# A change to a kernel

A Trainium2 kernel in Tile. Each change is traced through the code before it is run; then its result is given, and at the end why.

## The inputs

From the reference program:

~~~python
D_MODEL = 1024
BATCH = 1
SEQ = 512
DEPTH = 1
CTX_LEN = 256
GRID_W = 64
W_BRANCH = D_MODEL
N_BRANCH = 3
LRU_BLOCKS = 8
LRU_BW = W_BRANCH // LRU_BLOCKS
LRU_C = 8.0
CONV_W = 4
DIFF_HEAD_DIM = 64
DIFF_V_DIM = 2 * DIFF_HEAD_DIM
DIFF_HEADS = W_BRANCH // DIFF_V_DIM
SGU_GROUPS = 8
CHUNK = 128
Q_BLOCK = 128
ROPE_BASE = 10000.0
LN_EPS = 1e-5
RMS_EPS = 1e-5
D_IN = 9 * W_BRANCH + N_BRANCH * D_MODEL
SPLIT_POINTS = tuple(W_BRANCH * i for i in range(1, 10))
f32 = jnp.float32
kernel_name = "hybrid_rglru_diffattn_sgu_diffusion_block"
_first_inputs = setup_inputs
_narrow_inputs = setup_inputs
~~~

The reference program's inputs, by name, type and shape:

~~~text
x: float32 [1, 512, 1024]
c: float32 [1, 1024]
ctx: float32 [1, 256, 1024]
c_ctx: float32 [1024]
w_ada: float32 [1, 1024, 3072]
b_ada: float32 [1, 3072]
w_in: float32 [1, 1024, 12288]
b_in: float32 [1, 12288]
conv_w: float32 [1, 4, 1024]
conv_b: float32 [1, 1024]
lru_wa: float32 [1, 2, 8, 128, 128]
lru_ba: float32 [1, 2, 1024]
lru_wx: float32 [1, 2, 8, 128, 128]
lru_bx: float32 [1, 2, 1024]
lru_lambda: float32 [1, 2, 1024]
diff_lambda: float32 [1, 4, 64]
diff_norm_g: float32 [1, 128]
sgu_ln_g: float32 [1, 1024]
sgu_ln_b: float32 [1, 1024]
sgu_w: float32 [1, 8, 128, 128]
sgu_b: float32 [1, 8, 128]
w_branch: float32 [1, 3, 1024, 1024]
w_out: float32 [1, 1024, 1024]
ln_g: float32 [1, 1024]
ln_b: float32 [1, 1024]
~~~

## The kernel

This version passes the check below. Parts that the changes do not touch are left out, as marked.

~~~python
from contextlib import ExitStack
import numpy as np
import concourse.bass as bass
import concourse.tile as tile
from concourse import mybir
from concourse.masks import make_identity
from concourse._compat import with_exitstack
F32 = mybir.dt.float32
F32R = mybir.dt.float32r
AF = mybir.ActivationFunctionType
ALU = mybir.AluOpType
PSUM = bass.MemoryType.PSUM
P = 128
D = 1024
KT = 8
T = 512
TC = 256
TA = T + TC
H = 8
CW = 256
ALPHA = 2.0 ** 0.25
EPS = 1e-5
@with_exitstack
def block_kernel(ctx, tc, x, c, cctx_in, c_ctx, w_ada, b_ada, w_in, b_in, conv_w, conv_b,
# ... lines 25 to 28 left out
    V, S, G, PE = nc.vector, nc.scalar, nc.gpsimd, nc.tensor
    def f(ap):
        return ap.bitcast(F32)
    ctx.enter_context(tc.manual_schedule())
    cp = ctx.enter_context(tc.tile_pool(name="cp", bufs=1))
    gp = ctx.enter_context(tc.tile_pool(name="gp", bufs=1))
    wp = ctx.enter_context(tc.tile_pool(name="wp", bufs=2))
    acc = ctx.enter_context(tc.tile_pool(name="acc", bufs=2, space=PSUM))
    big = ctx.enter_context(tc.tile_pool(name="big", bufs=3, space=PSUM))
    def acc_t(name):
        return acc.tile([P, 512], F32, tag="acc", name=name)
    def big_t(name):
        return big.tile([P, 1024], F32, tag="big", name=name)
    def split(dst_h, dst_l, src):
        S.copy(dst_h, src)
        V.tensor_tensor(dst_l, src, f(dst_h), ALU.subtract)
    def mm3(ps, A, B, asl, bsl, first=True, last=True):
        n = len(asl)
        for i in range(n):
            ah, al = A[0][asl[i]], A[1][asl[i]]
            bh, bl = B[0][bsl[i]], B[1][bsl[i]]
            PE.matmul(ps, ah, bh, start=(first and i == 0), stop=False)
            PE.matmul(ps, ah, bl, start=False, stop=False)
            PE.matmul(ps, al, bh, start=False, stop=(last and i == n - 1))
    def proj_cm(ps, W, X, n0, n1, ks=range(KT)):
        mm3(ps, W, X, [np.s_[:, k, :] for k in ks], [np.s_[:, k, n0:n1] for k in ks],
            0 in ks, KT - 1 in ks)
    def proj_tm(ps, X, tt, W, ks=range(KT)):
        mm3(ps, X, W, [np.s_[:, k, tt * P:(tt + 1) * P] for k in ks],
            [np.s_[:, k, :] for k in ks], 0 in ks, KT - 1 in ks)
    reqs, pieces, raws, parts = [], [], {}, {}
    state = {"dma": 0, "conv": 0, "use": 0, "alloc": 0, "lo": G}
    def want(kind, src, c0):
        i = len(reqs)
        reqs.append((kind, src, c0, 1 if kind == "cm" else 2))
        pieces.extend([(i, 0)] if kind == "cm" else [(i, 0), (i, 1)])
    def w_dma():
        if state["dma"] >= len(pieces):
            return
        i, part = pieces[state["dma"]]
        kind, src, c0, _ = reqs[i]
        if kind == "cm":
            raw = wp.tile([P, KT, P], F32, tag="raw", bufs=3, name=f"raw{i}")
            nc.sync.dma_start(raw, src[:, c0:c0 + P].rearrange("(k p) c -> p k c", p=P))
        else:
            raw = wp.tile([P, KT // 2, CW], F32, tag="raw", bufs=3, name=f"raw{i}_{part}")
            nc.sync.dma_start(raw, src[part * 512:part * 512 + 512, c0:c0 + CW]
                              .rearrange("(k p) c -> p k c", p=P))
        raws[state["dma"]] = raw
        state["dma"] += 1
    def w_conv():
        j = state["conv"]
        i, part = pieces[j]
        kind = reqs[i][0]
        if kind == "cm":
            t = wp.tile([P, 2, KT, P], F32R, tag="w", bufs=4, name=f"w{i}")
            parts[i] = (t[:, 0], t[:, 1])
            h, l = parts[i]
        else:
            if part == 0:
                parts[i] = tuple(wp.tile([P, KT, CW], F32R, tag="w", bufs=4, name=f"w{i}{n}")
                                 for n in "hl")
            h, l = (t[:, 4 * part:4 * part + 4] for t in parts[i])
        if part == 0:
            state["alloc"] += reqs[i][3]
        S.copy(h, raws[j])
        state["lo"].tensor_tensor(l, raws[j], f(h), ALU.subtract)
        state["conv"] += 1
        w_dma()
    def pump(n=1):
        for _ in range(n):
            if state["conv"] >= len(pieces):
                return
            i, part = pieces[state["conv"]]
            held = sum(r[3] for r in reqs[:max(state["use"] - 1, 0)])
            if part == 0 and state["alloc"] + reqs[i][3] - held > 4:
                return
            w_conv()
    def w_next():
        i = state["use"]
        state["use"] += 1
        while state["conv"] < len(pieces) and pieces[state["conv"]][0] <= i:
            w_conv()
        return parts[i]
    win = w_in[0]
    def want_qk(h):
        want("cm", win, 3 * D + h * P)
        want("cm", win, 2 * D + h * P)
    def want_v(p):
        want("tm", win, 4 * D + p * CW)
    def want_gb(p):
        want("cm", win, 5 * D + 2 * p * P)
        want("cm", win, 5 * D + (2 * p + 1) * P)
    plan = [[("v0", 0), ("v1", 0), ("gb", 0)], [("qk", 2), ("v0", 1)], [("v1", 1), ("qk", 3)],
            [("qk", 4), ("gb", 1)], [("qk", 5), ("v0", 2)], [("v1", 2), ("qk", 6)],
            [("qk", 7), ("v0", 3)], [("v1", 3), ("gb", 2)]]
    want_qk(0)
    want_qk(1)
    for blk in plan + [[("gb", 3)]]:
        for kind, i in blk:
            {"qk": want_qk, "v0": want_v, "v1": lambda i: None, "gb": want_gb}[kind](i)
    want("cm", win, 0)
    for g in range(8):
        if g < 7:
            want("cm", win, (g + 1) * P)
        want("cm", win, 10 * D + g * P)
        want("cm", w_branch[0, 1], g * P)
    for g in range(8):
        want("cm", win, D + g * P)
    for j in range(4):
        want("tm", win, 7 * D + j * CW)
    for g in range(8):
        want("cm", win, 9 * D + g * P)
        want("cm", w_branch[0, 0], g * P)
    for j in range(4):
        want("tm", win, 6 * D + j * CW)
    for g in range(8):
        want("cm", win, 8 * D + g * P)
    for g in range(8):
        want("cm", win, 11 * D + g * P)
    for g in range(8):
        want("cm", w_branch[0, 2], g * P)
    for j in range(4):
        want("tm", w_out[0], j * CW)
    ident = cp.tile([P, P], F32, name="ident")
    make_identity(nc, ident)
    ones = cp.tile([P, P], F32, name="ones")
    V.memset(ones, 1.0 / P)
    epst = cp.tile([P, 1], F32, name="epst")
    V.memset(epst, EPS)
    tiny = cp.tile([P, 1], F32, name="tiny")
    V.memset(tiny, 2.0 ** -100)
    sc16 = cp.tile([P, 16], F32, name="sc16")
    colA = cp.tile([P, P], F32, name="colA")
    colB = cp.tile([P, P], F32, name="colB")
    colC = cp.tile([P, P], F32, name="colC")
    mods = cp.tile([P, 4, KT], F32, name="mods")
    gcol = cp.tile([P, 1], F32, name="gcol")
    nlam = cp.tile([P, 1], F32, name="nlam")
    n8sp = cp.tile([P, 16], F32, name="n8sp")
    p8sp = cp.tile([P, 16], F32, name="p8sp")
    xh = gp.tile([P, 2, KT, T], F32R, tag="x", name="xhl")
    X = (xh[:, 0], xh[:, 1])
    chl = gp.tile([P, 2, KT, TC], F32R, tag="c", name="chl")
    C = (chl[:, 0], chl[:, 1])
    def bcol(t):
        return colC[:, t:t + 1]
    pre = {}
    with tc.tile_pool(name="hd", bufs=1) as hd:
        rowA = hd.tile([P, P], F32, name="rowA")
        V.memset(rowA, 0.0)
        nc.sync.dma_start(rowA[0:8, :], c[0].rearrange("(k p) -> k p", p=P))
        nc.sync.dma_start(rowA[8:16, :], c_ctx.rearrange("(k p) -> k p", p=P))
        nc.sync.dma_start(rowA[16:40, :], b_ada[0].rearrange("(k p) -> k p", p=P))
        w32 = hd.tile([P, KT, 32], F32, name="w32")
        V.memset(w32, 0.0)
        rowB = hd.tile([P, P], F32, name="rowB")
        rowC = hd.tile([P, P], F32, name="rowC")
        V.memset(rowB, 0.0)
        V.memset(rowC, 0.0)
        xtok = hd.tile([P, 4, D], F32, name="xtok")
        ctok = hd.tile([P, 2, D], F32, name="ctok")
        dl = hd.tile([P, 4, 64], F32, name="dl")
        adaw = {}
        def load_ada(r):
            for c0 in (256 * r, 1024 + 256 * r):
                t = hd.tile([P, KT, 256], F32, tag="ada", bufs=5, name=f"ada{c0}")
                nc.sync.dma_start(t, w_ada[0][:, c0:c0 + 256].rearrange("(k p) c -> p k c", p=P))
                adaw[c0] = t
        for tt in range(4):
            nc.sync.dma_start(xtok[:, tt], x[0, tt * P:(tt + 1) * P, :])
        load_ada(0)
        w_dma()
        w_dma()
        w_dma()
        for tt in range(2):
            nc.sync.dma_start(ctok[:, tt], cctx_in[0, tt * P:(tt + 1) * P, :])
        load_ada(1)
        tb = big_t("tcolA")
        PE.transpose(tb[:, 0:P], rowA, ident)
        V.tensor_copy(colA, tb[:, 0:P])
        sg = hd.tile([P, 16], F32, name="sg16")
        S.activation(sg, colA[:, 0:16], AF.Sigmoid)
        V.tensor_tensor(sc16, sg, colA[:, 0:16], ALU.mult)
        V.tensor_copy(w32[:, :, 0], sc16[:, 0:8])
        V.tensor_copy(w32[:, :, 1], sc16[:, 8:16])
        xT = gp.tile([P, KT, T], F32, tag="h", name="xT")
        cT = hd.tile([P, KT, TC], F32, name="cT")
        def to_cm(tt):
            tb = big_t(f"tx{tt}")
            src = xtok[:, tt] if tt < 4 else ctok[:, tt - 4]
            for k in range(KT):
                PE.transpose(tb[:, k * P:(k + 1) * P], src[:, k * P:(k + 1) * P], ident)
            tbv = tb.rearrange("p (k t) -> p k t", k=KT)
            if tt < 4:
                dst = xT[:, :, tt * P:(tt + 1) * P]
            else:
                dst = cT[:, :, (tt - 4) * P:(tt - 3) * P]
            V.tensor_copy(dst[:, 0:4], tbv[:, 0:4])
            S.copy(dst[:, 4:8], tbv[:, 4:8])
        adas = {}
        def ada_mm(r):
            ps = acc_t(f"ada{r}")
            for k in range(KT):
                for j in range(4):
                    c0 = 256 * r + (1024 if j >= 2 else 0)
                    PE.matmul(ps[32 * j:32 * j + 32, 0:P], w32[:, k, :],
                              adaw[c0][:, k, (j % 2) * P:(j % 2) * P + P],
                              start=(k == 0), stop=(k == KT - 1), tile_position=(0, 32 * j))
            sb = hd.tile([P, P], F32, tag="adas", bufs=2, name=f"adas{r}")
            V.tensor_copy(sb, ps[:, 0:P])
            adas[r] = sb
        def ada_cols(r):
            tp = acc_t(f"adat{r}")
            PE.transpose(tp[:, 0:P], adas[r], ident)
            tv = tp[:, 0:P].rearrange("p (t j i) -> p t j i", t=2, j=2)
            for i in range(2):
                for sc in range(2):
                    o = 16 + 8 * sc + 2 * r
                    V.scalar_tensor_tensor(mods[:, 2 * i + sc, 2 * r:2 * r + 2], tv[:, sc, :, i],
                                           float(sc), colA[:, o:o + 2], op0=ALU.add, op1=ALU.add)
        def modulate(r, i):
            src, dst, n = ((xT, xh, T), (cT, chl, TC))[i]
            ks = (2 * r, 2 * r + 1)
            xms = []
            for k in ks:
                xm = hd.tile([P, n], F32, tag=f"xm{i}", bufs=2, name=f"xm{i}_{k}")
                V.tensor_scalar(xm, src[:, k, :], mods[:, 2 * i + 1, k:k + 1],
                                mods[:, 2 * i, k:k + 1], op0=ALU.mult, op1=ALU.add)
                xms.append(xm)
            for k, xm in zip(ks, xms):
                S.copy(dst[:, 0, k, :], xm)
            for k, xm in zip(ks, xms):
                (V if i == 0 else G).tensor_tensor(dst[:, 1, k, :], xm, f(dst[:, 0, k, :]),
                                                   ALU.subtract)
        for tt in range(4):
            to_cm(tt)
        ada_mm(0)
        w_conv()
        w_conv()
        w_conv()
        ada_cols(0)
        modulate(0, 0)
        to_cm(4)
        to_cm(5)
        modulate(0, 1)
        w_conv()
        state["use"] = 4
        bks = [big_t(f"pre{i}") for i in range(3)]
        for h in range(2):
            pre["k", h], pre["q", h] = bks[h][:, 0:512], bks[h][:, 512:1024]
            pre["kc", h] = bks[2][:, 512 * h:512 * h + TC]
        for r in range(4):
            ks = range(2 * r, 2 * r + 2)
            proj_cm(pre["k", 0], parts[0], X, 0, T, ks)
            if r < 3:
                ada_mm(r + 1)
            proj_cm(pre["q", 0], parts[1], X, 0, T, ks)
            if r < 3:
                ada_cols(r + 1)
                modulate(r + 1, 0)
                modulate(r + 1, 1)
                if r < 2:
                    load_ada(r + 2)
            proj_cm(pre["k", 1], parts[2], X, 0, T, ks)
            proj_cm(pre["q", 1], parts[3], X, 0, T, ks)
            for h in range(2):
                proj_cm(pre["kc", h], parts[2 * h], C, 0, TC, ks)
        bi = b_in[0].rearrange("(k p) -> k p", p=P)
        nc.sync.dma_start(rowC[0:96, :], bi)
        nc.sync.dma_start(rowB[104:105, :], diff_norm_g)
        nc.sync.dma_start(dl, diff_lambda[0].rearrange("r d -> (r d)").partition_broadcast(P))
        nc.sync.dma_start(rowB[72:88, :], lru_lambda[0].rearrange("d (k p) -> (d k) p", p=P))
        nc.sync.dma_start(rowB[0:32, :], conv_w[0].rearrange("j (k p) -> (j k) p", p=P))
        nc.sync.dma_start(rowB[32:40, :], conv_b[0].rearrange("(k p) -> k p", p=P))
        nc.sync.dma_start(rowB[40:56, :], lru_ba[0].rearrange("d (k p) -> (d k) p", p=P))
        nc.sync.dma_start(rowB[56:72, :], lru_bx[0].rearrange("d (k p) -> (d k) p", p=P))
        nc.sync.dma_start(rowB[88:96, :], sgu_b[0])
        tb = acc_t("tcolB")
        PE.transpose(tb[:, 0:P], rowC, ident)
        PE.transpose(tb[:, P:2 * P], rowB, ident)
        V.tensor_copy(colC, tb[:, 0:P])
        V.tensor_copy(colB, tb[:, P:2 * P])
        pr = hd.tile([P, 2, 64], F32, name="pr")
        V.tensor_tensor(pr, dl[:, 0:4:2, :], dl[:, 1:4:2, :], ALU.mult)
        l2 = hd.tile([P, 2], F32, name="l2")
        V.tensor_reduce(l2, pr, mybir.AxisListType.X, ALU.add)
        e2 = hd.tile([P, 2], F32, name="e2")
        S.preload_act_table_set("natural_log_exp_and_others")
        S.activation(e2, l2, AF.Exp)
        V.scalar_tensor_tensor(nlam, e2[:, 1:2], -(0.8 - 0.6), e2[:, 0:1], op0=ALU.add,
                               op1=ALU.subtract)
        V.tensor_scalar(gcol, colB[:, 104:105], 1.0 - (0.8 - 0.6), None, op0=ALU.mult)
    sp16 = {n: cp.tile([P, 16], F32, name="sp" + n) for n in ("ab", "mx", "y", "z", "z2", "q")}
    def softplus():
        lam = colB[:, 72:88]
        ab, mx, y, z, z2, q = (sp16[n] for n in ("ab", "mx", "y", "z", "z2", "q"))
        V.tensor_scalar(ab, lam, -1.0, None, op0=ALU.mult)
        V.tensor_scalar(mx, ab, 0.0, None, op0=ALU.max)
        V.tensor_tensor(ab, ab, lam, ALU.max)
        S.activation(y, ab, AF.Exp, scale=-1.0)
        V.tensor_scalar(z, y, 2.0, None, op0=ALU.add)
        V.reciprocal(z, z)
        V.tensor_tensor(z, z, y, ALU.mult)
        V.tensor_tensor(z2, z, z, ALU.mult)
        V.memset(q, 2.0 / 19)
        for n in range(17, 0, -2):
            V.tensor_tensor(q, q, z2, ALU.mult)
            V.tensor_scalar(q, q, 2.0 / n, None, op0=ALU.add)
        V.tensor_tensor(q, q, z, ALU.mult)
        V.tensor_tensor(q, q, mx, ALU.add)
        V.tensor_scalar(p8sp, q, 8.0, None, op0=ALU.mult)
        V.tensor_scalar(n8sp, q, -8.0, None, op0=ALU.mult)
    ob = gp.tile([P, H, T], F32, tag="h", name="ob")
    shmask = [(i + 16) % 32 for i in range(32)]
    at = tc.alloc_tile_pool(name="at", bufs=1, reuse_waits="tile")
    ropc = at.tile([P, T], F32, name="ropc")
    rops = at.tile([P, T], F32, name="rops")
    nc.sync.dma_start(ropc, rope_c)
    nc.sync.dma_start(rops, rope_s)
    vhl, qds, kds, sbs = {}, {}, {}, {}
    chores = []
    def chore(cost, tag, fn):
        chores.append((cost, tag, fn))
    def drain(budget):
        while chores and budget > 0:
            cost, _, fn = chores.pop(0)
            budget -= cost
            fn()
    def drain_tag(tag):
        while any(t == tag for _, t, _ in chores):
            chores.pop(0)[2]()
    zq = []
    def z_evac(ps, b, name):
        if name in ("k1", "q1"):
            z = ob[:, 6 + (name == "q1"), :]
            S.activation(z, ps, AF.Identity, bias=b)
            return z
        if len(zq) >= 2:
            drain_tag(zq.pop(0))
        z = at.tile([P, T], F32, tag="z", bufs=2, name="z" + name)
        S.activation(z, ps, AF.Identity, bias=b)
        zq.append(name)
        return z
    def rope(z, name):
        t = {}
        def c0():
            t[0] = at.tile([P, T], F32, tag="t1", bufs=1, name="t1" + name)
            V.stream_shuffle(t[0], z, shmask)
        chore(0.6, name, c0)
        chore(0.6, name, lambda: V.tensor_tensor(z, z, ropc, ALU.mult))
        chore(0.6, name, lambda: V.tensor_tensor(t[0], t[0], rops, ALU.mult))
        chore(0.6, name, lambda: V.tensor_tensor(z, z, t[0], ALU.add))
    def q_evac(h, ps):
        n = f"q{h}"
        z = z_evac(ps, bcol(16 + h), n)
        rope(z, n)
        qd = at.tile([P, 4, T], F32R, tag="qd", bufs=2, name="qd" + n)
        qds[h] = qd
        def fin(m):
            a, b = slice(64 * m, 64 * m + 64), slice(64 - 64 * m, 128 - 64 * m)
            V.tensor_scalar(qd[a, 2 * m, :], z[a], 0.125, None, op0=ALU.mult)
            V.scalar_tensor_tensor(qd[a, 2 * m + 1, :], z[a], 0.125, f(qd[a, 2 * m, :]),
                                   op0=ALU.mult, op1=ALU.subtract)
            G.dma_start(qd[b, 2 * m:2 * m + 2, :], qd[a, 2 * m:2 * m + 2, :])
        chore(0.9, n, lambda: fin(0))
        chore(0.9, n, lambda: fin(1))
    def k_split(kd, z, sl, m):
        a, b = slice(64 * m, 64 * m + 64), slice(64 - 64 * m, 128 - 64 * m)
        V.tensor_copy(kd[a, m, sl], z[a])
        V.tensor_tensor(kd[b, m, sl], z[a], f(kd[a, m, sl]), ALU.subtract)
    def k_evac(h, ps):
        n = f"k{h}"
        z = z_evac(ps, bcol(24 + h), n)
        rope(z, n)
        kds[h] = at.tile([P, 2, TA], F32R, tag="kd", bufs=2, name="kd" + n)
        for m in range(2):
            chore(0.9, n, lambda m=m: k_split(kds[h], z, slice(0, T), m))
    def kc_evac(h, ps):
        drain_tag(f"c{h - 1}")
        zc = at.tile([P, TC], F32, tag="zc", bufs=1, name=f"zc{h}")
        S.activation(zc, ps, AF.Identity, bias=bcol(24 + h))
        for m in range(2):
            chore(0.5, f"c{h}", lambda m=m: k_split(kds[h], zc, slice(T, TA), m))
    def v_alloc(p):
        bv = at.tile([P, CW], F32, tag="bv", bufs=1, name=f"bv{p}")
        nc.sync.dma_start(bv, b_in[0, 4 * D + p * CW:4 * D + (p + 1) * CW].partition_broadcast(P))
        for h in (2 * p, 2 * p + 1):
            vhl[h] = (at.tile([P, 6, P], F32R, tag="vh", bufs=3, name=f"vh{h}"),
                      at.tile([P, 6, P], F32R, tag="vl", bufs=3, name=f"vl{h}"))
        vhl["b", p] = bv
    def v_evac(p, tt, ps):
        vt = at.tile([P, CW], F32, tag="vt", bufs=1, name=f"vt{p}_{tt}")
        V.tensor_tensor(vt, ps, vhl["b", p], ALU.add)
        for hh in range(2):
            vh, vl = vhl[2 * p + hh]
            S.copy(vh[:, tt, :], vt[:, hh * P:(hh + 1) * P])
            G.tensor_tensor(vl[:, tt, :], vt[:, hh * P:(hh + 1) * P], f(vh[:, tt, :]),
                            ALU.subtract)
    def v_group(p, W, tt):
        ps = acc_t(f"v{p}_{tt}")
        if tt < 4:
            proj_tm(ps[:, 0:CW], X, tt, W)
        else:
            proj_tm(ps[:, 0:CW], C, tt - 4, W)
        pump()
        v_evac(p, tt, ps[:, 0:CW])
    def ob_gate(h):
        G.tensor_tensor(ob[:, h, :], ob[:, h, :], sbs[h], ALU.mult)
    done = set()
    def units(kind, i):
        W = {}
        if kind == "qk":
            def u0():
                W[0] = w_next()
                ps = acc_t(f"k{i}")
                proj_cm(ps, W[0], X, 0, T)
                pump()
                k_evac(i, ps)
            def u1():
                ps = acc_t(f"kc{i}")
                proj_cm(ps[:, 0:TC], W[0], C, 0, TC)
                pump()
                kc_evac(i, ps[:, 0:TC])
            def u2():
                ps = acc_t(f"q{i}")
                proj_cm(ps, w_next(), X, 0, T)
                pump()
                q_evac(i, ps)
            return [(5.2, u0), (2.6, u1), (5.2, u2)]
        if kind in ("v0", "v1"):
            def mk(tt):
                def u():
                    if tt == 0:
                        vhl["w", i] = w_next()
                        v_alloc(i)
                    v_group(i, vhl["w", i], tt)
                return u
            return [(2.6, mk(tt)) for tt in (range(3) if kind == "v0" else range(3, 6))]
        pss = []
        def g0(hh):
            ps = acc_t(f"gb{i}{hh}")
            proj_cm(ps, w_next(), X, 0, T)
            pump()
            pss.append(ps)
            if hh == 0:
                return
            for j in range(2):
                h = 2 * i + j
                sg = at.tile([P, T], F32, tag="sg", bufs=3, name=f"sgb{h}")
                S.activation(sg, pss[j], AF.Sigmoid, bias=bcol(40 + h))
                V.scalar_tensor_tensor(sg, pss[j], bcol(40 + h), sg, op0=ALU.add, op1=ALU.mult)
                sbs[h] = sg
                if h in done:
                    ob_gate(h)
            S.preload_act_table_set("natural_log_exp_and_others")
        return [(5.2, lambda: g0(0)), (5.2, lambda: g0(1))]
    for h in range(2):
        k_evac(h, pre["k", h])
        q_evac(h, pre["q", h])
        kc_evac(h, pre["kc", h])
        if h == 0:
            drain(99)
    es, sms, wts = {}, {}, {}
    def scores(i):
        h, qt = divmod(i, 4)
        for t in (f"q{h}", f"k{h}", f"c{h}"):
            drain_tag(t)
        qs = slice(qt * P, (qt + 1) * P)
        sps = []
        for m in range(2):
            sp = big_t(f"s{i}_{m}")
            for sl in (slice(0, 512), slice(512, TA)):
                for j in range(2):
                    PE.matmul(sp[:, sl], qds[h][:, 2 * m + j, qs], kds[h][:, m, sl],
                              start=(j == 0), stop=(j == 1))
            sps.append(sp)
        return sps
    def softmax(i, sps):
        sm = at.tile([P, 2], F32, tag="sm", bufs=2, name=f"sm{i}")
        mxn = at.tile([P, 2], F32, tag="mxn", bufs=2, name=f"mxn{i}")
        es[i] = []
        for m in range(2):
            V.tensor_reduce(mxn[:, m:m + 1], sps[m][:, 0:TA], mybir.AxisListType.X, ALU.max,
                            negate=True)
            e = sps[1][:, 0:TA]
            if m == 0:
                e = at.tile([P, TA], F32, tag="e0", bufs=2, name=f"e0_{i}")
            S.activation(e, sps[m][:, 0:TA], AF.Exp, bias=mxn[:, m:m + 1], accum_out=sm[:, m:m + 1])
            es[i].append(e)
        sms[i] = sm
    def combine(i):
        sm, (e0, e1) = sms[i], es[i]
        V.reciprocal(sm, sm)
        V.tensor_tensor(sm[:, 1:2], sm[:, 1:2], nlam, ALU.mult)
        V.tensor_scalar(e0, e0, sm[:, 0:1], None, op0=ALU.mult)
        V.scalar_tensor_tensor(e0, e1, sm[:, 1:2], e0, op0=ALU.mult, op1=ALU.add)
    def transp(i):
        tp = big_t(f"t{i}")
        for kt in range(6):
            PE.transpose(tp[:, kt * P:(kt + 1) * P], es[i][0][:, kt * P:(kt + 1) * P], ident)
        return tp
    def wt_split(i, tp):
        h, qt = divmod(i, 4)
        if qt == 0:
            wts[h] = (at.tile([P, 6, T], F32R, tag="wth", name=f"wth{h}"),
                      at.tile([P, 6, T], F32R, tag="wtl", name=f"wtl{h}"))
        qs = slice(qt * P, (qt + 1) * P)
        split(wts[h][0][:, :, qs], wts[h][1][:, :, qs],
              tp[:, 0:TA].rearrange("p (k q) -> p k q", k=6))
    def values(h):
        ps = acc_t(f"o{h}")
        ix = [np.s_[:, kt, :] for kt in range(6)]
        mm3(ps, vhl[h], wts[h], ix, ix)
        sq = at.tile([P, T], F32, tag="sg", bufs=3, name=f"sq{h}")
        S.activation(sq, ps, AF.Square)
        V.tensor_scalar(ob[:, h, :], ps, gcol, None, op0=ALU.mult)
        return sq
    def rms(h, sq):
        pm = acc_t(f"ms{h}")
        PE.matmul(pm, ones, sq, start=True, stop=True)
        S.activation(sq, pm, AF.Ln, bias=epst)
        S.activation(sq, sq, AF.Exp, scale=-0.5)
        G.tensor_tensor(ob[:, h, :], ob[:, h, :], sq, ALU.mult)
        done.add(h)
        if h in sbs:
            ob_gate(h)
    def after_scores(i, sqs):
        h, qt = divmod(i, 4)
        if qt == 0 and h > 0:
            sqs.append((h - 1, values(h - 1)))
        wt_split(i, transp(i))
    def finish(sqs):
        while sqs:
            rms(*sqs.pop(0))
    sqs = []
    for i in range(4 * H):
        h, qt = divmod(i, 4)
        if qt == 0:
            todo = [u for kind, j in plan[h] for u in units(kind, j)]
            total, spent = sum(t for t, _ in todo), 0.0
        softmax(i, scores(i))
        drain(2.0)
        n = 0
        while n == 0 or (todo and (spent < total * (qt + 1) / 4 - 0.1 or qt == 3)):
            if todo:
                t, u = todo.pop(0)
                spent += t
                u()
            if n == 0:
                if i > 0:
                    after_scores(i - 1, sqs)
                combine(i)
                drain(2.5)
            else:
                finish(sqs)
                drain(1.0)
            n += 1
        finish(sqs)
        if i == 0:
            softplus()
        pump()
    todo = units("gb", 3)
    todo.pop(0)[1]()
    after_scores(31, sqs)
    todo.pop(0)[1]()
    sqs.append((7, values(7)))
    ps0 = acc_t("xa0")
    W = w_next()
    proj_cm(ps0, W, X, 0, T)
    pump()
    finish(sqs)
    ps1 = acc_t("xac0")
    proj_cm(ps1[:, 0:TC], W, C, 0, TC)
    at.release()
    g2 = ctx.enter_context(tc.tile_pool(name="g2", bufs=1, reuse_waits="tile"))
    hs = g2.tile([P, 2, KT, T], F32R, tag="hs", name="hsB")
    ha = g2.tile([P, H, T], F32, tag="h2", name="ha")
    HS = (hs[:, 0], hs[:, 1])
    lr = tc.alloc_tile_pool(name="lr", bufs=1, reuse_waits="tile")
    NJ = T + 2 + TC
    lraw, lws, xcs, xhl2, RIA = {}, {}, {}, {}, {}
    def lru_dma(g):
        wl = lr.tile([P, 4, P], F32, tag="lw", bufs=1, name=f"lw{g}")
        for j, w in enumerate((lru_wa, lru_wx)):
            nc.sync.dma_start(wl[:, j:4:2, :], w[0, :, g].rearrange("d p q -> p d q"))
        lraw[g] = wl
    def lru_w(g):
        lwh = lr.tile([P, 4, P], F32R, tag="lwh", bufs=1, name=f"lwh{g}")
        lwl = lr.tile([P, 4, P], F32R, tag="lwl", bufs=1, name=f"lwl{g}")
        S.copy(lwh, lraw[g])
        G.tensor_tensor(lwl, lraw[g], f(lwh), ALU.subtract)
        lws[g] = (lwh, lwl)
        if g < 7:
            lru_dma(g + 1)
    pad = lr.tile([P, 773], F32, name="pad")
    for a, b in ((0, 2), (514, 516), (772, 773)):
        V.memset(pad[:, a:b], 0.0)
    def conv_in(g, ps0, ps1):
        V.tensor_scalar(pad[:, 2:514], ps0, bcol(g), None, op0=ALU.add)
        V.tensor_scalar(pad[:, 516:772], ps1[:, 0:TC], bcol(g), None, op0=ALU.add)
    def conv(g):
        xc = lr.tile([P, NJ], F32, tag="xc", bufs=2, name=f"xc{g}")
        V.tensor_scalar(xc, pad[:, 0:NJ], colB[:, g:g + 1], colB[:, 32 + g:33 + g],
                        op0=ALU.mult, op1=ALU.add)
        for jj in range(1, 4):
            V.scalar_tensor_tensor(xc, pad[:, jj:jj + NJ], colB[:, 8 * jj + g:8 * jj + g + 1], xc,
                                   op0=ALU.mult, op1=ALU.add)
        xcs[g] = xc
    def conv_split(g):
        xch = lr.tile([P, NJ], F32R, tag="xch", bufs=1, name=f"xch{g}")
        xcl = lr.tile([P, NJ], F32R, tag="xcl", bufs=1, name=f"xcl{g}")
        S.copy(xch, xcs[g])
        G.tensor_tensor(xcl, xcs[g], f(xch), ALU.subtract)
        xhl2[g] = (xch, xcl)
    def blockdiag(g):
        RI = []
        for d in range(2):
            for w, bc in ((0, 40), (1, 56)):
# ... lines 648 to 650 left out
                t = lr.tile([P, NJ], F32, tag=f"ri{w}", bufs=2, name=f"rt{g}{d}{w}")
# ... lines 652 to 654 left out
        R, I = [RI[0], RI[2]], [RI[1], RI[3]]
        A = []
        for d in range(2):
            G.tensor_tensor(I[d], I[d], xcs[g], ALU.mult)
        for d in range(2):
            a = lr.tile([P, NJ], F32, tag="a", bufs=2, name=f"a{g}{d}")
# ... lines 661 to 663 left out
        for d in range(2):
            a2 = lr.tile([P, NJ], F32, tag="a2", bufs=1, name=f"a2{g}{d}")
# ... lines 666 to 668 left out
    def lru_sqrt(g):
        for r in RIA[g][0]:
            S.activation(r, r, AF.Sqrt, bias=tiny)
    def lru_scan(g):
        R, I, A = RIA[g]
# ... lines 674 to 693 left out
    for g in range(8):
        if g < 7:
            W = w_next()
# ... lines 697 to 707 left out
        if g == 0:
            for h in range(8):
                split(hs[:, 0, h, :], hs[:, 1, h, :], ob[:, h, :])
            macc = gp.tile([P, KT, T], F32, tag="h", name="macc")
        ps = acc_t(f"gt1{g}")
        proj_cm(ps, w_next(), X, 0, T)
        pump()
        sgm = lr.tile([P, T], F32, tag="sgm", bufs=1, name=f"sgm1{g}")
        S.activation(sgm, ps, AF.Sigmoid, bias=bcol(80 + g))
# ... lines 717 to 720 left out
        ps = acc_t(f"y1{g}")
# ... lines 722 to 731 left out
    sp = tc.alloc_tile_pool(name="sp", bufs=1, reuse_waits="tile")
    def silu_gate(col0, hsrc, hset, name, ps=None, before=None):
        for g in range(8):
# ... lines 735 to 740 left out
            sg = sp.tile([P, T], F32, tag="sg", bufs=2, name=f"sg{name}{g}")
# ... lines 742 to 747 left out
    hsA = g2.tile([P, 2, KT, T], F32R, tag="hs", name="hsA")
    silu_gate(1, lambda g: ha[:, g, :], hsA, "ga", ps=ps0)
    def bcast(src, name):
        t = sp.tile([P, D], F32, tag="bc", bufs=2, name=name)
        nc.sync.dma_start(t, src.partition_broadcast(P))
        return t
    def proj_tokens(dst, bias, name):
        for j in range(4):
            W = w_next()
            for tt in range(4):
                ps = acc_t(f"{name}{j}_{tt}")
                proj_tm(ps[:, 0:CW], X, tt, W)
                pump()
                V.tensor_tensor(dst[:, tt, j * CW:(j + 1) * CW], ps[:, 0:CW],
                                bias[:, j * CW:(j + 1) * CW], ALU.add)
    vz = sp.tile([P, 4, D], F32, name="vz")
    proj_tokens(vz, bcast(b_in[0, 7 * D:8 * D], "bvv"), "sv")
    lg = bcast(sgu_ln_g[0], "lg")
    lb = bcast(sgu_ln_b[0], "lb")
    mv = sp.tile([P, 4, 2], F32, name="mv")
    rs = sp.tile([P, 4], F32, name="rs")
    def ln_stats():
        for tt in range(4):
            st = sp.tile([P, 2, 6], F32, tag="st", bufs=2, name=f"st{tt}")
            for i in range(2):
                V.bn_stats(st[:, i, :], vz[:, tt, i * 512:(i + 1) * 512])
            V.bn_aggr(mv[:, tt, :], st)
        S.activation(rs, mv[:, :, 1], AF.Sqrt, bias=epst)
        V.reciprocal(rs, rs)
    def ln_apply(tt):
        V.tensor_scalar(vz[:, tt, :], vz[:, tt, :], mv[:, tt, 0:1], rs[:, tt:tt + 1],
                        op0=ALU.subtract, op1=ALU.mult)
        V.tensor_tensor(vz[:, tt, :], vz[:, tt, :], lg, ALU.mult)
        V.tensor_tensor(vz[:, tt, :], vz[:, tt, :], lb, ALU.add)
    wss = []
    def sgu_w_prep(g):
        ws = sp.tile([P, P], F32, tag="ws", bufs=3, name=f"ws{g}")
        nc.sync.dma_start(ws, sgu_w[0, g])
        tp = big_t(f"wst{g}")
        PE.transpose(tp[:, 0:P], ws, ident)
        wsh = sp.tile([P, P], F32R, tag=f"wsh{g}", name=f"wsh{g}")
        wsl = sp.tile([P, P], F32R, tag=f"wsl{g}", name=f"wsl{g}")
        split(wsh, wsl, tp[:, 0:P])
        wss.append((wsh, wsl))
    ln_stats()
    for g in range(8):
        ps = acc_t(f"gt0{g}")
        proj_cm(ps, w_next(), X, 0, T)
        pump()
        sgm = sp.tile([P, T], F32, tag="sg", bufs=2, name=f"sgm0{g}")
        S.activation(sgm, ps, AF.Sigmoid, bias=bcol(72 + g))
        ps = acc_t(f"y0{g}")
        proj_cm(ps, w_next(), (hsA[:, 0], hsA[:, 1]), 0, T)
        pump()
        V.tensor_tensor(sgm, ps, sgm, ALU.mult)
# ... lines 803 to 806 left out
    u = gp.tile([P, 4, D], F32, tag="c", name="u")
    proj_tokens(u, bcast(b_in[0, 6 * D:7 * D], "bu"), "u")
    def sgu_mm(g):
        vnh = sp.tile([P, 4, P], F32R, tag="vnh", bufs=1, name=f"vnh{g}")
        vnl = sp.tile([P, 4, P], F32R, tag="vnl", bufs=1, name=f"vnl{g}")
        gs = slice(g * P, (g + 1) * P)
        split(vnh, vnl, vz[:, :, gs])
        ps = big_t(f"sgu{g}")[:, 0:T].rearrange("p (n c) -> p n c", n=4)
        mm3(ps, wss[g], (vnh, vnl), [np.s_[:, :]], [np.s_[:, :, :]])
        V.scalar_tensor_tensor(u[:, :, gs], ps, colB[:, 88 + g:89 + g], u[:, :, gs], op0=ALU.add,
                               op1=ALU.mult)
    sut = {}
    def su_before(g):
        if g < 7:
            sgu_mm(g + 1)
        tp = big_t(f"su{g}")
        for tt in range(4):
            PE.transpose(tp[:, tt * P:(tt + 1) * P], u[:, tt, g * P:(g + 1) * P], ident)
        sut[g] = tp[:, 0:T]
    sgu_mm(0)
    hsC = g2.tile([P, 2, KT, T], F32R, tag="hs", name="hsC")
    silu_gate(8, lambda g: sut[g], hsC, "gc", before=su_before)
    sgc = g2.tile([P, KT, T], F32, tag="h2", name="sgc")
    for g in range(8):
        ps = acc_t(f"gt2{g}")
# ... lines 832 to 835 left out
    op = ctx.enter_context(tc.tile_pool(name="op", bufs=1, reuse_waits="tile"))
    lg = op.tile([P, D], F32, name="lgo")
    nc.sync.dma_start(lg, ln_g[0].partition_broadcast(P))
    lb = op.tile([P, D], F32, name="lbo")
    nc.sync.dma_start(lb, ln_b[0].partition_broadcast(P))
    gt = op.tile([P, D], F32, name="gt")
    nc.sync.dma_start(gt, b_ada[0, 2 * D:3 * D].partition_broadcast(P))
    adg = {}
    w32 = op.tile([P, KT, 32], F32, name="w32o")
    V.memset(w32, 0.0)
    V.tensor_copy(w32[:, :, 0], sc16[:, 0:8])
    def gate_load(r):
        for j in range(4):
            c0 = 2 * D + j * 256 + r * P
            t = op.tile([P, KT, P], F32, tag=f"adg{j}", name=f"adg{r}{j}")
            nc.sync.dma_start(t, w_ada[0][:, c0:c0 + P].rearrange("(k p) c -> p k c", p=P))
            adg[j] = t
    def gate_row(r):
        ps = big_t(f"gr{r}")
        for k in range(KT):
            for j in range(4):
                PE.matmul(ps[32 * j:32 * j + 32, 0:P], w32[:, k, :], adg[j][:, k, :],
                          start=(k == 0), stop=(k == KT - 1), tile_position=(0, 32 * j))
        sb = op.tile([P, P], F32, tag="grs", bufs=2, name=f"grs{r}")
        V.tensor_copy(sb, ps[:, 0:P])
        gb = op.tile([P, 4, P], F32, tag="grb", bufs=1, name=f"grb{r}")
        for j in range(4):
            G.partition_broadcast(gb[:, j, :], sb[32 * j:32 * j + 1, :])
        gv = gt.rearrange("p (j r c) -> p j r c", j=4, r=2)[:, :, r, :]
        V.tensor_tensor(gv, gv, gb, ALU.add)
    gate_load(0)
    xr = gp.tile([P, 4, D], F32, tag="c", name="xr")
    mhl = gp.tile([P, 2, KT, T], F32R, tag="x", name="mhl")
    for g in range(8):
        ps = acc_t(f"y2{g}")
        proj_cm(ps, w_next(), (hsC[:, 0], hsC[:, 1]), 0, T)
        pump()
        V.tensor_tensor(sgc[:, g, :], ps, sgc[:, g, :], ALU.mult)
        V.tensor_tensor(macc[:, g, :], macc[:, g, :], sgc[:, g, :], ALU.add)
        split(mhl[:, 0, g, :], mhl[:, 1, g, :], macc[:, g, :])
        if g == 1:
            nc.sync.dma_start(xr, x[0].rearrange("(t p) d -> p t d", p=P))
        if g == 2:
            gate_row(0)
            gate_load(1)
        if g == 5:
            gate_row(1)
    M = (mhl[:, 0], mhl[:, 1])
    def outp(tt, j, W):
        ps = acc_t(f"out{tt}_{j}")
        proj_tm(ps[:, 0:CW], M, tt, W)
        pump()
        cs = slice(j * CW, (j + 1) * CW)
        tm = op.tile([P, CW], F32, tag="tm", bufs=2, name=f"tm{tt}_{j}")
        V.tensor_tensor(tm, ps[:, 0:CW], gt[:, cs], ALU.mult)
        V.scalar_tensor_tensor(xr[:, tt, cs], xr[:, tt, cs], ALPHA, tm, op0=ALU.mult, op1=ALU.add)
    for j in range(2):
        W = w_next()
        for tt in range(4):
            outp(tt, j, W)
    W2 = w_next()
    W3 = w_next()
    for tt in range(4):
        outp(tt, 2, W2)
        outp(tt, 3, W3)
        st = op.tile([P, 2, 6], F32, tag="sto", bufs=2, name=f"sto{tt}")
        for i in range(2):
            V.bn_stats(st[:, i, :], xr[:, tt, i * 512:(i + 1) * 512])
        mv = op.tile([P, 2], F32, tag="mvo", bufs=2, name=f"mvo{tt}")
        V.bn_aggr(mv, st)
        rs = op.tile([P, 1], F32, tag="rso", bufs=2, name=f"rso{tt}")
        S.activation(rs, mv[:, 1:2], AF.Sqrt, bias=epst)
        V.reciprocal(rs, rs)
        V.tensor_scalar(xr[:, tt, :], xr[:, tt, :], mv[:, 0:1], rs, op0=ALU.subtract,
                        op1=ALU.mult)
        V.tensor_tensor(xr[:, tt, :], xr[:, tt, :], lg, ALU.mult)
        V.tensor_tensor(xr[:, tt, :], xr[:, tt, :], lb, ALU.add)
        nc.sync.dma_start(out[0, tt * P:(tt + 1) * P, :], xr[:, tt, :])
_INS = ["x", "c", "ctx", "c_ctx", "w_ada", "b_ada", "w_in", "b_in", "conv_w", "conv_b",
        "lru_wa", "lru_ba", "lru_wx", "lru_bx", "lru_lambda", "diff_lambda", "diff_norm_g",
        "sgu_ln_g", "sgu_ln_b", "sgu_w", "sgu_b", "w_branch", "w_out", "ln_g", "ln_b"]
_OUTS = [((1, T, D), "float32")]
def _rope_tables():
# ... lines 919 to 925 left out
    for p in range(P):
        a, half, k = (p // 32) % 2, (p // 16) % 2, p % 16
        ang = (row if a == 0 else col) * freqs[k]
        cs[p] = np.cos(ang)
        sn[p] = np.sin(ang) if half else -np.sin(ang)
    return cs, sn
def kernel(**inputs):
    import concourse.bacc as _bacc
# ... lines 934 to 940 left out
    for name, a in given.items():
        arrays[f"in_{name}_dram"] = a
        args.append(nc.dram_tensor(f"in_{name}_dram", a.shape, _mybir.dt.from_np(a.dtype),
                                   kind="ExternalInput").ap())
    for i, (shape, dtype) in enumerate(_OUTS):
        dt = _mybir.dt.from_np(np.dtype(dtype))
        args.append(nc.dram_tensor(f"out_{i}_dram", shape, dt, kind="ExternalOutput").ap())
# ... lines 948 to 952 left out
~~~

## The check

Each version is built for the chip and then run in the instruction-level simulator with its race detector on. The run must end, and the outputs must be finite and agree with the reference within bounds. A version can fail by a data race, a semaphore race, a deadlock, NaN or inf, wrong values, a read of memory that it has not written, or a refusal by the build. The simulator fills memory that was never written with NaN and refuses most reads of bytes that still belong to an earlier tile. Tile gives a tile its slot at its first write; tiles of one tag take their slots in the order in which the code first writes them, while other ready work may be reordered; a deadlock over slots is found when the kernel is built.

## Change 1, to the kernel above

~~~diff
--- before.py
+++ after.py
@@ -116,17 +116,16 @@
         want("cm", win, 2 * D + h * P)
     def want_v(p):
         want("tm", win, 4 * D + p * CW)
-    def want_gb(p):
-        want("cm", win, 5 * D + 2 * p * P)
-        want("cm", win, 5 * D + (2 * p + 1) * P)
-    plan = [[("v0", 0), ("v1", 0), ("gb", 0)], [("qk", 2), ("v0", 1)], [("v1", 1), ("qk", 3)],
-            [("qk", 4), ("gb", 1)], [("qk", 5), ("v0", 2)], [("v1", 2), ("qk", 6)],
-            [("qk", 7), ("v0", 3)], [("v1", 3), ("gb", 2)]]
+    def want_gb(h):
+        want("cm", win, 5 * D + h * P)
+    plan = [("gb", 0, 0), ("gb", 1, 0), ("qk", 2, 3), ("v", 1, 6), ("qk", 3, 7), ("qk", 4, 11),
+            ("v", 2, 14), ("qk", 5, 15), ("qk", 6, 19), ("v", 3, 22), ("qk", 7, 23), ("gb", 2, 0),
+            ("gb", 3, 0), ("gb", 4, 0), ("gb", 5, 0), ("gb", 6, 31), ("gb", 7, 32)]
     want_qk(0)
     want_qk(1)
-    for blk in plan + [[("gb", 3)]]:
-        for kind, i in blk:
-            {"qk": want_qk, "v0": want_v, "v1": lambda i: None, "gb": want_gb}[kind](i)
+    want_v(0)
+    for kind, i, _ in plan:
+        {"qk": want_qk, "v": want_v, "gb": want_gb}[kind](i)
     want("cm", win, 0)
     for g in range(8):
         if g < 7:
@@ -175,6 +174,8 @@
         return colC[:, t:t + 1]
     pre = {}
     with tc.tile_pool(name="hd", bufs=1) as hd:
+        xtok = hd.tile([P, 4, D], F32, name="xtok")
+        ctok = hd.tile([P, 2, D], F32, name="ctok")
         rowA = hd.tile([P, P], F32, name="rowA")
         V.memset(rowA, 0.0)
         nc.sync.dma_start(rowA[0:8, :], c[0].rearrange("(k p) -> k p", p=P))
@@ -186,13 +187,11 @@
         rowC = hd.tile([P, P], F32, name="rowC")
         V.memset(rowB, 0.0)
         V.memset(rowC, 0.0)
-        xtok = hd.tile([P, 4, D], F32, name="xtok")
-        ctok = hd.tile([P, 2, D], F32, name="ctok")
         dl = hd.tile([P, 4, 64], F32, name="dl")
         adaw = {}
         def load_ada(r):
             for c0 in (256 * r, 1024 + 256 * r):
-                t = hd.tile([P, KT, 256], F32, tag="ada", bufs=5, name=f"ada{c0}")
+                t = hd.tile([P, KT, 256], F32, tag="ada", bufs=6, name=f"ada{c0}")
                 nc.sync.dma_start(t, w_ada[0][:, c0:c0 + 256].rearrange("(k p) c -> p k c", p=P))
                 adaw[c0] = t
         for tt in range(4):
@@ -200,10 +199,21 @@
         load_ada(0)
         w_dma()
         w_dma()
-        w_dma()
         for tt in range(2):
             nc.sync.dma_start(ctok[:, tt], cctx_in[0, tt * P:(tt + 1) * P, :])
         load_ada(1)
+        w_dma()
+        load_ada(2)
+        bi = b_in[0].rearrange("(k p) -> k p", p=P)
+        nc.sync.dma_start(rowC[0:96, :], bi)
+        nc.sync.dma_start(rowB[104:105, :], diff_norm_g)
+        nc.sync.dma_start(dl, diff_lambda[0].rearrange("r d -> (r d)").partition_broadcast(P))
+        nc.sync.dma_start(rowB[72:88, :], lru_lambda[0].rearrange("d (k p) -> (d k) p", p=P))
+        nc.sync.dma_start(rowB[0:32, :], conv_w[0].rearrange("j (k p) -> (j k) p", p=P))
+        nc.sync.dma_start(rowB[32:40, :], conv_b[0].rearrange("(k p) -> k p", p=P))
+        nc.sync.dma_start(rowB[40:56, :], lru_ba[0].rearrange("d (k p) -> (d k) p", p=P))
+        nc.sync.dma_start(rowB[56:72, :], lru_bx[0].rearrange("d (k p) -> (d k) p", p=P))
+        nc.sync.dma_start(rowB[88:96, :], sgu_b[0])
         tb = big_t("tcolA")
         PE.transpose(tb[:, 0:P], rowA, ident)
         V.tensor_copy(colA, tb[:, 0:P])
@@ -264,15 +274,15 @@
         for tt in range(4):
             to_cm(tt)
         ada_mm(0)
+        ada_cols(0)
+        state["lo"] = V
         w_conv()
         w_conv()
-        w_conv()
-        ada_cols(0)
+        load_ada(3)
         modulate(0, 0)
         to_cm(4)
         to_cm(5)
         modulate(0, 1)
-        w_conv()
         state["use"] = 4
         bks = [big_t(f"pre{i}") for i in range(3)]
         for h in range(2):
@@ -281,29 +291,23 @@
         for r in range(4):
             ks = range(2 * r, 2 * r + 2)
             proj_cm(pre["k", 0], parts[0], X, 0, T, ks)
-            if r < 3:
+            proj_cm(pre["q", 0], parts[1], X, 0, T, ks)
+            if r == 3:
+                proj_cm(pre["kc", 0], parts[0], C, 0, TC, ks)
+            else:
                 ada_mm(r + 1)
-            proj_cm(pre["q", 0], parts[1], X, 0, T, ks)
+            if r == 0:
+                w_conv()
+                w_conv()
+            proj_cm(pre["k", 1], parts[2], X, 0, T, ks)
             if r < 3:
                 ada_cols(r + 1)
                 modulate(r + 1, 0)
                 modulate(r + 1, 1)
-                if r < 2:
-                    load_ada(r + 2)
-            proj_cm(pre["k", 1], parts[2], X, 0, T, ks)
             proj_cm(pre["q", 1], parts[3], X, 0, T, ks)
-            for h in range(2):
-                proj_cm(pre["kc", h], parts[2 * h], C, 0, TC, ks)
-        bi = b_in[0].rearrange("(k p) -> k p", p=P)
-        nc.sync.dma_start(rowC[0:96, :], bi)
-        nc.sync.dma_start(rowB[104:105, :], diff_norm_g)
-        nc.sync.dma_start(dl, diff_lambda[0].rearrange("r d -> (r d)").partition_broadcast(P))
-        nc.sync.dma_start(rowB[72:88, :], lru_lambda[0].rearrange("d (k p) -> (d k) p", p=P))
-        nc.sync.dma_start(rowB[0:32, :], conv_w[0].rearrange("j (k p) -> (j k) p", p=P))
-        nc.sync.dma_start(rowB[32:40, :], conv_b[0].rearrange("(k p) -> k p", p=P))
-        nc.sync.dma_start(rowB[40:56, :], lru_ba[0].rearrange("d (k p) -> (d k) p", p=P))
-        nc.sync.dma_start(rowB[56:72, :], lru_bx[0].rearrange("d (k p) -> (d k) p", p=P))
-        nc.sync.dma_start(rowB[88:96, :], sgu_b[0])
+            if r < 3:
+                proj_cm(pre["kc", 0], parts[0], C, 0, TC, ks)
+            proj_cm(pre["kc", 1], parts[2], C, 0, TC, ks)
         tb = acc_t("tcolB")
         PE.transpose(tb[:, 0:P], rowC, ident)
         PE.transpose(tb[:, P:2 * P], rowB, ident)
@@ -456,7 +460,7 @@
                 pump()
                 q_evac(i, ps)
             return [(5.2, u0), (2.6, u1), (5.2, u2)]
-        if kind in ("v0", "v1"):
+        if kind == "v":
             def mk(tt):
                 def u():
                     if tt == 0:
@@ -464,31 +468,30 @@
                         v_alloc(i)
                     v_group(i, vhl["w", i], tt)
                 return u
-            return [(2.6, mk(tt)) for tt in (range(3) if kind == "v0" else range(3, 6))]
-        pss = []
-        def g0(hh):
-            ps = acc_t(f"gb{i}{hh}")
+            return [(2.6, mk(tt)) for tt in range(6)]
+        def u():
+            ps = acc_t(f"gb{i}")
             proj_cm(ps, w_next(), X, 0, T)
             pump()
-            pss.append(ps)
-            if hh == 0:
-                return
-            for j in range(2):
-                h = 2 * i + j
-                sg = at.tile([P, T], F32, tag="sg", bufs=3, name=f"sgb{h}")
-                S.activation(sg, pss[j], AF.Sigmoid, bias=bcol(40 + h))
-                V.scalar_tensor_tensor(sg, pss[j], bcol(40 + h), sg, op0=ALU.add, op1=ALU.mult)
-                sbs[h] = sg
-                if h in done:
-                    ob_gate(h)
+            sg = at.tile([P, T], F32, tag="sg", bufs=3, name=f"sgb{i}")
+            S.activation(sg, ps, AF.Sigmoid, bias=bcol(40 + i))
+            V.scalar_tensor_tensor(sg, ps, bcol(40 + i), sg, op0=ALU.add, op1=ALU.mult)
+            sbs[i] = sg
+            if i in done:
+                ob_gate(i)
             S.preload_act_table_set("natural_log_exp_and_others")
-        return [(5.2, lambda: g0(0)), (5.2, lambda: g0(1))]
+        return [(5.2, u)]
     for h in range(2):
         k_evac(h, pre["k", h])
         q_evac(h, pre["q", h])
         kc_evac(h, pre["kc", h])
         if h == 0:
+            w_conv()
+            w_conv()
             drain(99)
+    state["lo"] = G
+    for _, u in units("v", 0):
+        u()
     es, sms, wts = {}, {}, {}
     def scores(i):
         h, qt = divmod(i, 4)
@@ -562,23 +565,22 @@
         while sqs:
             rms(*sqs.pop(0))
     sqs = []
+    todo = [(t, e, u) for kind, j, e in plan for t, u in units(kind, j)]
+    pace, spent = 6.0, 0.0
     for i in range(4 * H):
-        h, qt = divmod(i, 4)
-        if qt == 0:
-            todo = [u for kind, j in plan[h] for u in units(kind, j)]
-            total, spent = sum(t for t, _ in todo), 0.0
         softmax(i, scores(i))
         drain(2.0)
+        spent = max(spent, pace * (i - 0.5))
         n = 0
-        while n == 0 or (todo and (spent < total * (qt + 1) / 4 - 0.1 or qt == 3)):
-            if todo:
-                t, u = todo.pop(0)
+        while n == 0 or (todo and spent < pace * (i + 1) - 2.5 and i >= todo[0][1]):
+            if todo and i >= todo[0][1]:
+                t, _, u = todo.pop(0)
                 spent += t
                 u()
             if n == 0:
+                combine(i)
                 if i > 0:
                     after_scores(i - 1, sqs)
-                combine(i)
                 drain(2.5)
             else:
                 finish(sqs)
@@ -588,10 +590,10 @@
         if i == 0:
             softplus()
         pump()
-    todo = units("gb", 3)
-    todo.pop(0)[1]()
+    while len(todo) > 1:
+        todo.pop(0)[2]()
     after_scores(31, sqs)
-    todo.pop(0)[1]()
+    todo.pop(0)[2]()
     sqs.append((7, values(7)))
     ps0 = acc_t("xa0")
     W = w_next()
@@ -780,9 +782,10 @@
         V.tensor_tensor(vz[:, tt, :], vz[:, tt, :], lg, ALU.mult)
         V.tensor_tensor(vz[:, tt, :], vz[:, tt, :], lb, ALU.add)
     wss = []
+    wsall = sp.tile([P, 8, P], F32, name="wsall")
+    nc.sync.dma_start(wsall, sgu_w[0].rearrange("g p q -> p g q"))
     def sgu_w_prep(g):
-        ws = sp.tile([P, P], F32, tag="ws", bufs=3, name=f"ws{g}")
-        nc.sync.dma_start(ws, sgu_w[0, g])
+        ws = wsall[:, g, :]
         tp = big_t(f"wst{g}")
         PE.transpose(tp[:, 0:P], ws, ident)
         wsh = sp.tile([P, P], F32R, tag=f"wsh{g}", name=f"wsh{g}")
@@ -881,6 +884,7 @@
         if g == 5:
             gate_row(1)
     M = (mhl[:, 0], mhl[:, 1])
+    sto = op.tile([P, 4, 3, 6], F32, name="sto")
     def outp(tt, j, W):
         ps = acc_t(f"out{tt}_{j}")
         proj_tm(ps[:, 0:CW], M, tt, W)
@@ -893,23 +897,28 @@
         W = w_next()
         for tt in range(4):
             outp(tt, j, W)
+            if j == 1:
+                V.bn_stats(sto[:, tt, 0, :], xr[:, tt, 0:512])
     W2 = w_next()
     W3 = w_next()
+    cut = 768
     for tt in range(4):
         outp(tt, 2, W2)
         outp(tt, 3, W3)
-        st = op.tile([P, 2, 6], F32, tag="sto", bufs=2, name=f"sto{tt}")
-        for i in range(2):
-            V.bn_stats(st[:, i, :], xr[:, tt, i * 512:(i + 1) * 512])
+        V.bn_stats(sto[:, tt, 1, :], xr[:, tt, 512:1024])
         mv = op.tile([P, 2], F32, tag="mvo", bufs=2, name=f"mvo{tt}")
-        V.bn_aggr(mv, st)
+        V.bn_aggr(mv, sto[:, tt, 0:2, :])
         rs = op.tile([P, 1], F32, tag="rso", bufs=2, name=f"rso{tt}")
         S.activation(rs, mv[:, 1:2], AF.Sqrt, bias=epst)
         V.reciprocal(rs, rs)
-        V.tensor_scalar(xr[:, tt, :], xr[:, tt, :], mv[:, 0:1], rs, op0=ALU.subtract,
-                        op1=ALU.mult)
-        V.tensor_tensor(xr[:, tt, :], xr[:, tt, :], lg, ALU.mult)
-        V.tensor_tensor(xr[:, tt, :], xr[:, tt, :], lb, ALU.add)
+        nm = op.tile([P, 1], F32, tag="nmo", bufs=2, name=f"nmo{tt}")
+        V.scalar_tensor_tensor(nm, mv[:, 0:1], -1.0, rs, op0=ALU.mult, op1=ALU.mult)
+        a, b = xr[:, tt, 0:cut], xr[:, tt, cut:D]
+        S.activation(b, b, AF.Identity, bias=nm, scale=rs)
+        G.tensor_tensor(b, b, lg[:, cut:D], ALU.mult)
+        G.tensor_tensor(b, b, lb[:, cut:D], ALU.add)
+        V.scalar_tensor_tensor(a, a, mv[:, 0:1], lg[:, 0:cut], op0=ALU.subtract, op1=ALU.mult)
+        V.scalar_tensor_tensor(a, a, rs, lb[:, 0:cut], op0=ALU.mult, op1=ALU.add)
         nc.sync.dma_start(out[0, tt * P:(tt + 1) * P, :], xr[:, tt, :])
 _INS = ["x", "c", "ctx", "c_ctx", "w_ada", "b_ada", "w_in", "b_in", "conv_w", "conv_b",
         "lru_wa", "lru_ba", "lru_wx", "lru_bx", "lru_lambda", "diff_lambda", "diff_norm_g",
~~~

### Trace

1. Hunks in order.
 - Plan: a flat list of `(kind, i, earliest)` entries; `want_gb` asks for one head; `want_v(0)` comes fifth. Tag "w".
 - hd: `xtok`, `ctok` declared earlier; "ada" bufs 5 to 6; third `w_dma()` moved; `load_ada(2)` and nine row DMAs moved up.
 - `ada_cols(0)` moved; `state["lo"] = V`; two w_convs, then `load_ada(3)`.
 - r loop: projections reordered, two w_convs at r == 0; old row DMAs removed.
 - units: "v" has six parts; gb has one head and one PSUM tile.
 - Two w_convs after head 0; lo back to G; `units("v", 0)` run before the main loop.
 - Main loop: pace 6.0, gates on `i`, `combine(i)` before `after_scores(i - 1, sqs)`.
 - `wsall` replaces tag "ws".
 - Tail: `sto`, early bn_stats, `nm`, normalisation split over S, G and V.

2. Do the requests match the consumers? Requests 0..3 are k0, q0, k1, q1; 4 is v0 (pieces 4, 5); 5 and 6 are gb0, gb1; 7 and 8 are qk2. `state["use"] = 4`, so the first `w_next()` in `units("v", 0)` gives 4. `todo` flattens the same `plan`, and only `todo[0]` is ever popped, so the order holds through gb7; then comes `want("cm", win, 0)` for xa0. Order agrees.

3. Slots of "w" (4). Converts 0 and 1 come before the r loop; 2 and 3 come at r == 0, before `proj_cm(pre["k", 1], parts[2], ...)`. All four slots are full. Pieces 4 and 5 are converted after head 0's evacuations, with tiles w4h and w4l taking the slots of k0 and q0, whose last PE reads (r == 3, kc 0 included) are already issued and wait on nothing from these converts. alloc is 6. First v pump: 6+1-4 = 3, allowed; second: 7+1-4 = 4, allowed; third: 8+1-4 = 5, returns. No cycle.

4. Slots of "raw" (3) and the sync queue. Pieces 0..2 are loaded first; convert 0 issues piece 3, convert 1 issues piece 4, then `load_ada(3)`. Piece 3 waits for convert 0's S copy and V subtract. V has `ada_cols(0)` ahead of that, which needs `ada_mm(0)`, whose weights `load_ada(0)` sit earlier in the queue. `load_ada(3)` takes the two slots of ada 0 and ada 1024, last read by the already issued `ada_mm(0)`. The queue drains.

5. Row DMAs before the memsets? `V.memset(rowB, 0.0)` and `V.memset(rowC, 0.0)` still precede them in the code, and Tile orders the overlapping writes. `bi` has 12288/128 = 96 rows. The transposes into tcolB follow. Removing the old block takes away only the late position of these writes.

6. Does each r have its inputs? At r the loop reads k-tiles 2r, 2r+1; `modulate(r+1, ...)` runs in trip r after k1. For r = 0 `modulate(0, 0)` and `modulate(0, 1)` precede. For r = 3, trip 2 wrote tiles 6, 7 of X and C, so the earlier kc0 finds them. `ada_mm(3)` runs at r = 2, after `load_ada(3)`. PSUM: k and q sit in separate 2 KiB banks, and kc0 at columns 0:256 and kc1 at 512:768 also have a bank each. The Trainium skill's PSUM page says that a first matmul clears bits over the whole bank and the quadrants it writes; no two groups share one here, and each has start only at k = 0.

7. hd space with 6 ada tiles, in bytes: xtok 16384, ctok 8192, rows 1536, w32 1024, dl 1024, ada 49152, cT 8192, adas 1024, xm 6144, pr 512, small about 128: 93312. cp about 3392, gp 65536, wp 12288+32768 = 45056. Total 207296 against the SBUF page's usable space of about 208 KiB. Rounding every small tile to 128 bytes adds about 1200 and still fits.

8. Main loop run by hand, `spent` and units. i=0: gb0, 5.2. i=1: gb1, 10.4. i=2: gate 3, none. i=3: max(10.4, 15) = 15, k2 20.2, kc2 22.8. i=4: q2 28.0. i=6: 33, three v parts to 40.8. i=7: two, 46.0. i=8: the sixth, 48.6, then k3 53.8. i=9: kc3, q3, 61.6. i=11: k4, kc4; i=12: q4. i=14..16: v2, then k5; i=17: kc5, q5. i=19, 20: qk6. i=22..24: v3, then k7; i=25: kc7, q7, 157.6. i=26..29: gb2 to gb5. i=31: gb6. Left: gb7, so `while len(todo) > 1` does nothing.
 Heads 2..7 are needed at i = 8, 12, 16, 20, 24, 28; each is ready.

9. Do kd and qd (bufs 2) overwrite live data or block? kd2 takes kd0 at i=3, after `scores(3)` was issued at the top of that trip; kd4 at 11 after `scores(11)`; kd6 at 19 after `scores(19)`; kd7 at 24 after `scores(23)`. qd follows later each time. Their first writes are in FIFO chores, so PE never waits on a later scores. Closed by gates 3, 7, 11, 15, 19, 23.

10. vh and vl (bufs 3). values(h) runs at i = 4h+5. vh3 needs vh0, read at 5; v1 starts at 6. vh4, vh5 need vh1 (9) and vh2 (13); v2 starts at 14. vh6, vh7 need vh3 (17), vh4 (21); v3 starts at 22. Uses: values(2) at 13, v1 complete at 8; values(4) at 21, v2 at 16; values(6) at 29, v3 at 24.

11. "sg" (bufs 3). sgb0 and sgb1 stay live from the start; sq0 at i=5 takes the third. `rms(0)` then gates and frees sgb0 before sq1 at i=9, and `rms(1)` frees sgb1. gb2..gb6 find their head in `done`, so `ob_gate` runs once at creation; sgb7 is written before `values(7)` and gated in `rms`. Each head is gated exactly once.

12. Does `combine(i)` first block "big" (3) or "e0" (2)? Live are s_i_0, s_i_1 and t(i-1); e0_i and e0_{i-1}. combine(i) waits only on exps already queued; transp(i-1) waits on combine(i-1). `after_scores` still issues `values(h - 1)` before a new wth is written. The order is free of a cycle.

13. `wsall`: DMA writes [P, 8, P] as p g q; slice g equals the old `sgu_w[0, g]`. It adds 4096-1536 = 2560 bytes. Printed sp tiles make about 45.2 KB; with g2 49152 and the 113984 below, about 208400, under about 212,800 by about 4.4 KB.

14. Tail. `sto[:, tt, 0]` is written at j == 1, when columns 0:512 of that tt are final; `sto[:, tt, 1]` after j 2 and 3; bn_aggr reads 0:2 only, so the unwritten third row is never read. nm = -mean*rs; b = b*rs + nm, then lg, lb on G, all in SBUF. a = ((a-mean)*lg)*rs + lb. Same values. Per the ScalarE page scale and bias may be per-partition pointers. The output DMA reads after both halves.

15. Forecast: no fault stands. The riskiest new access is kd2 reusing kd0 at i=3, closed by gate 3 with `softmax(i, scores(i))` ahead of the units; next is the hd space, closed by the byte sum. A pass is expected.

Verdict before the run: it passes the check (chance of passing: 87 in 100).

### Result

The version passed the check.

## Why change 1 passed

A near version deadlocked:

~~~text
DeadlockException: Deadlock detected!
Tile w13_1579 (needed by I-1580, InstTensorCopy from kernel.py::94) is waiting for a slot of tag 'w' of pool 'wp' (bufs=4); all of that tag's slots are held by w11_1390, w12_1551, w9h_1175, w9l_1176.
Tile raw15_1582 (needed by I-1583, InstDMACopy from kernel.py::72) is waiting for a slot of tag 'raw' of pool 'wp' (bufs=3); all of that tag's slots are held by raw13_1323, raw14_0_1393, raw14_1_1554.
Tile q3_1671 (needed by I-1672, InstMatmult from kernel.py::50) is waiting for a slot of tag 'acc' of pool 'acc' (bufs=2); all of that tag's slots are held by kc3_1603, o1_1634.
[cut]
~~~

From that version to this one (the hunks that bear on the fault; 4 others are left out):

~~~diff
--- before.py
+++ after.py
@@ -117,16 +117,14 @@
     def want_v(p):
         want("tm", win, 4 * D + p * CW)
-    def want_gb(p):
-        want("cm", win, 5 * D + 2 * p * P)
-        want("cm", win, 5 * D + (2 * p + 1) * P)
-    plan = [[("gb", 0)], [("qk", 2), ("v0", 1)], [("qk", 3), ("v1", 1)], [("qk", 4), ("v0", 2)],
-            [("qk", 5), ("v1", 2)], [("qk", 6), ("gb", 1)], [("qk", 7), ("v0", 3)],
-            [("v1", 3), ("gb", 2)]]
+    def want_gb(h):
+        want("cm", win, 5 * D + h * P)
+    plan = [("gb", 0, 0), ("gb", 1, 0), ("qk", 2, 3), ("v", 1, 6), ("qk", 3, 7), ("qk", 4, 11),
+            ("v", 2, 14), ("qk", 5, 15), ("qk", 6, 19), ("v", 3, 22), ("qk", 7, 23), ("gb", 2, 0),
+            ("gb", 3, 0), ("gb", 4, 0), ("gb", 5, 0), ("gb", 6, 31), ("gb", 7, 32)]
     want_qk(0)
     want_qk(1)
     want_v(0)
-    for blk in plan + [[("gb", 3)]]:
-        for kind, i in blk:
-            {"qk": want_qk, "v0": want_v, "v1": lambda i: None, "gb": want_gb}[kind](i)
+    for kind, i, _ in plan:
+        {"qk": want_qk, "v": want_v, "gb": want_gb}[kind](i)
     want("cm", win, 0)
     for g in range(8):
@@ -471,23 +469,17 @@
                     v_group(i, vhl["w", i], tt)
                 return u
-            return [(2.6, mk(tt)) for tt in (range(3) if kind == "v0" else range(3, 6))]
-        pss = []
-        def g0(hh):
-            ps = acc_t(f"gb{i}{hh}")
+            return [(2.6, mk(tt)) for tt in range(6)]
+        def u():
+            ps = acc_t(f"gb{i}")
             proj_cm(ps, w_next(), X, 0, T)
             pump()
-            pss.append(ps)
-            if hh == 0:
-                return
-            for j in range(2):
-                h = 2 * i + j
-                sg = at.tile([P, T], F32, tag="sg", bufs=3, name=f"sgb{h}")
-                S.activation(sg, pss[j], AF.Sigmoid, bias=bcol(40 + h))
-                V.scalar_tensor_tensor(sg, pss[j], bcol(40 + h), sg, op0=ALU.add, op1=ALU.mult)
-                sbs[h] = sg
-                if h in done:
-                    ob_gate(h)
+            sg = at.tile([P, T], F32, tag="sg", bufs=3, name=f"sgb{i}")
+            S.activation(sg, ps, AF.Sigmoid, bias=bcol(40 + i))
+            V.scalar_tensor_tensor(sg, ps, bcol(40 + i), sg, op0=ALU.add, op1=ALU.mult)
+            sbs[i] = sg
+            if i in done:
+                ob_gate(i)
             S.preload_act_table_set("natural_log_exp_and_others")
-        return [(5.2, lambda: g0(0)), (5.2, lambda: g0(1))]
+        return [(5.2, u)]
     for h in range(2):
         k_evac(h, pre["k", h])
~~~

The delicate place is slot reuse in tag "w". `pump` uses `held = sum(r[3] for r in reqs[:max(state["use"] - 1, 0)])`, treating every request before the newest `w_next()` as finished. While requests remain to be converted, the code therefore needs each weight's last matmul issued before the next `w_next()`; only the last two, `W2` and `W3`, are fetched together. `return [(2.6, mk(tt)) for tt in range(6)]`, with the flat `todo` popped in order, keeps all six value groups together.

The near version put `("qk", 3)` between `("v0", 1)` and `("v1", 1)`. Request 9 (`w9h`, `w9l`) still had three groups to serve when k3's `w_next()` raised use to 11. held became 12, and w13 was allowed: 15+1-12 = 4.

In the message w13's copy waits for a slot while w9h and w9l hold two. w9 is freed only by value matmuls behind q3 on the tensor queue, and q3 waits for an "acc" slot held by kc3 and o1. The copy is I-1580, numbered before the tile kc3_1603, so kc3's evacuation by `S.activation` sits behind that copy on the scalar queue.

The earlier passing kernel also split the groups, but `("v0", 1)` and `("v1", 1)` were adjacent in the plan, so no `w_next()` came between them.

The trace in hindsight. The forecast was right, but the trace partly reached the reason. Step 3 applied the pump budget to request 4 only, and step 8's run (v1 at trips 6 to 8, then k3) shows the six groups together; neither states that `held` needs this. Step 15 named kd2 as the riskiest access, while the near run broke on tag "w".

Step 7's "cp about 3392" holds: the printed cp tiles sum to 3280 bytes, and Tile's padding of the four [P, 1] tiles to 32 bytes per partition adds 112. Step 13 rests partly on left-out silu_gate lines.

Recounted and sound: the pacing of step 8, the slot uses of 9 to 11. The pass settles the doubts over space, slot order and the split normalisation for the simulator; the chip is not run.

To carry over. When a reordering of work units shares a weight pool whose budget frees every request before the latest fetch, check that each weight's last read is issued before the next fetch.
